# A change to a kernel

A Trainium2 kernel in Tile. Each change is traced through the code before it is run; then its result is given, and at the end why.

## The inputs

From the reference program:

~~~python
D_MODEL = 1024
BATCH = 1
SEQ = 512
DEPTH = 1
CTX_LEN = 256
GRID_W = 64
GLA_HEADS = 4
GLA_DK = 128
GLA_DV = 256
GLA_RANK = 16
GLA_TAU = 16.0
GLA_CHUNK = 64
GLA_QK = GLA_HEADS * GLA_DK
GLA_V = GLA_HEADS * GLA_DV
RET_HEADS = 4
RET_DK = 128
RET_DV = 256
RET_CHUNK = 128
RET_QK = RET_HEADS * RET_DK
RET_V = RET_HEADS * RET_DV
ROPE_BASE = 10000.0
N_GROUPS = 4
EXPERTS_PER_GROUP = 8
N_EXPERTS = N_GROUPS * EXPERTS_PER_GROUP
TOP_K = 2
EXPERT_FF = 256
MOE_BLOCK = 128
NORM_EPS = 1e-6
IN_SPLITS = (GLA_QK, GLA_QK, GLA_V, GLA_V, GLA_RANK, GLA_RANK,
             RET_QK, RET_QK, RET_V, RET_V, D_MODEL, D_MODEL)
IN_WIDTH = sum(IN_SPLITS)
kernel_name = 'hybrid_gla_retention_hmoe_dit_block'
_drawn_inputs = setup_inputs
def setup_inputs(seed: int = 0) -> dict:
    key = jax.random.key(seed)
    ks = jax.random.split(key, 24)
    def nrm(k, shape, scale):
        return jax.random.normal(k, shape, jnp.float32) * scale
    D = D_MODEL
    return {
        'x': nrm(ks[0], (BATCH, SEQ, D), 1.0),
        'c': nrm(ks[1], (BATCH, D), 1.0),
        'ctx': nrm(ks[2], (BATCH, CTX_LEN, D), 1.0),
        'c_ctx': nrm(ks[3], (D,), 1.0),
        'w_ada': nrm(ks[4], (DEPTH, D, 6 * D), D ** -0.5),
        'b_ada': nrm(ks[5], (DEPTH, 6 * D), 0.02),
        'norm_mix': 1.0 + nrm(ks[6], (DEPTH, D), 0.05),
        'norm_ffn': 1.0 + nrm(ks[7], (DEPTH, D), 0.05),
        'w_in': nrm(ks[8], (DEPTH, D, IN_WIDTH), D ** -0.5),
        'gla_lr_w': nrm(ks[9], (DEPTH, 2, GLA_RANK, GLA_QK), GLA_RANK ** -0.5),
        'gla_lr_b': nrm(ks[10], (DEPTH, 2, GLA_QK), 0.1),
        'gla_norm': 1.0 + nrm(ks[11], (DEPTH, GLA_DV), 0.05),
        'w_branch_gla': nrm(ks[12], (DEPTH, GLA_V, D), GLA_V ** -0.5),
        'w_branch_ret': nrm(ks[13], (DEPTH, RET_V, D), RET_V ** -0.5),
        'w_out': nrm(ks[14], (DEPTH, D, D), D ** -0.5),
        'w_router_group': nrm(ks[15], (DEPTH, D, N_GROUPS), D ** -0.5),
        'b_router_group': nrm(ks[16], (DEPTH, N_GROUPS), 0.01),
        'w_router_expert': nrm(ks[17], (DEPTH, D, N_EXPERTS), D ** -0.5),
        'b_router_expert': nrm(ks[18], (DEPTH, N_EXPERTS), 0.01),
        'w_expert_gate': nrm(ks[19], (DEPTH, N_EXPERTS, D, EXPERT_FF), D ** -0.5),
        'w_expert_up': nrm(ks[20], (DEPTH, N_EXPERTS, D, EXPERT_FF), D ** -0.5),
        'w_expert_down': nrm(ks[21], (DEPTH, N_EXPERTS, EXPERT_FF, D), EXPERT_FF ** -0.5),
        'norm_final': 1.0 + nrm(ks[22], (D,), 0.05),
    }
def setup_inputs(seed=0):
    import zlib
    import numpy as np
    out = dict(_drawn_inputs(seed))
    spreads = {}
    factors = {'b_router_group': 5.789, 'b_router_expert': 2.854, 'gla_lr_b': 2.741}
    for name, (base, spread) in spreads.items():
        noise = np.random.default_rng([zlib.crc32(name.encode()), seed]).standard_normal(out[name].shape)
        drawn = base * np.exp(spread * noise) if base else spread * noise
        out[name] = __import__('jax').numpy.asarray(drawn.astype(out[name].dtype))
    for name, factor in factors.items():
        out[name] = (out[name] * factor).astype(out[name].dtype)
    return out
~~~

## The kernel

This version passes the check below. Parts that the changes do not touch are left out, as marked.

~~~python
import math
from contextlib import ExitStack, nullcontext
from functools import partial
import numpy as np
import concourse.bass as bass
import concourse.tile as tile
from concourse import mybir
from concourse._compat import with_exitstack
F32 = mybir.dt.float32
F32R = mybir.dt.float32r
I32 = mybir.dt.int32
U8 = mybir.dt.uint8
U32 = mybir.dt.uint32
AF = mybir.ActivationFunctionType
OP = mybir.AluOpType
PSUM = bass.MemoryType.PSUM
D = 1024
T = 512
TC = 256
NK = 8
H = 4
DK = 128
DV = 256
EPS = 1e-6
# ... lines 25 to 30 stand in the diff
V_C, V_CC, V_NM, V_BA, V_GN, V_LB, V_N, V_N1 = 0, 8, 16, 24, 72, 74, 82, 72
K_ID, K_DM, K_QF, K_QB, K_KD, K_CO, K_SI, K_TR, K_N = 0, 128, 640, 1152, 1664, 1688, 2200, 2712, 2840
# ... lines 33 to 51 stand in the diff
    k[:, K_ID:K_ID + 128] = np.eye(128)
    hh = np.arange(H, dtype=np.float64)
    lf, lb = np.log1p(-2.0 ** (-5.0 - hh)), np.log1p(-2.0 ** (-5.5 - hh))
    s, t = p[:, None].astype(np.float64), p[None, :].astype(np.float64)
# ... lines 56 to 66 left out
    for i, pos in enumerate((tt // 64, tt % 64)):
# ... lines 68 to 84 left out
def kernel_body(ctx: ExitStack, tc: tile.TileContext, io, dbg=None):
    nc = tc.nc
    dbg = dbg or {}
    sb = ctx.enter_context(tc.tile_pool(name="sb", bufs=1))
    ps = ctx.enter_context(tc.tile_pool(name="ps", bufs=1, space=PSUM))
    dram = ctx.enter_context(tc.tile_pool(name="dram", bufs=1, space=bass.MemoryType.DRAM))
    st_x, st_w = ExitStack(), ExitStack()
    px = st_x.enter_context(tc.tile_pool(name="px", bufs=1, side="right", reuse_waits="tile"))
    pw = st_w.enter_context(tc.tile_pool(name="pw", bufs=1, reuse_waits="tile"))
    def t4(shape, name, dt=F32):
        return sb.tile(shape, dt, name=name, tag="s4", bufs=N4)
    def t2(shape, name, dt=F32):
        return pw.tile(shape, dt, name=name, tag="s2", bufs=N2)
    def t1(shape, name, dt=F32):
        return pw.tile(shape, dt, name=name, tag="s1", bufs=N1)
    def small(n, name, bufs=4):
        return sb.tile([128, n], F32, name=name, bufs=bufs)
    def pj(shape=(128, 512)):
        return ps.tile(list(shape), F32, name="pj", bufs=4)
    def sc(shape=(128, 512)):
        return ps.tile(list(shape), F32, name="sc", bufs=4)
    def rsqrt(var, n, name, eng, half=False, plus=None):
        v, y, a = small(n, name + "v"), small(n, name + "y"), small(n, name + "a")
        if plus is None:
            nc.vector.tensor_scalar(v, var, EPS, None, op0=OP.add)
        else:
            nc.vector.scalar_tensor_tensor(v, var, EPS, plus, op0=OP.add, op1=OP.add)
        nc.vector.tensor_scalar(y.bitcast(I32), v.bitcast(I32), -0.5, float(0x5f3759df), op0=OP.mult, op1=OP.add)
        eng.tensor_scalar(v, v, -0.5, None, op0=OP.mult)
        for _ in range(3):
            if n == 1 and eng is nc.vector:
                eng.scalar_tensor_tensor(a, y, y, v, op0=OP.mult, op1=OP.mult)
            else:
                eng.tensor_mul(a, y, y)
                eng.tensor_mul(a, a, v)
            if eng is nc.vector:
                eng.scalar_tensor_tensor(y, a, 1.5, y, op0=OP.add, op1=OP.mult)
            else:
                eng.tensor_scalar(a, a, 1.5, None, op0=OP.add)
                eng.tensor_mul(y, y, a)
# ... lines 125 to 130 stand in the diff
    vT = sb.tile([128, V_N], F32, name="vT")
    def vectors(parts, a, b):
        vecs = t1([b - a, 128], "vecs")
        for name, at, n, q in parts:
            src = io[name]
            q.dma_start(vecs[at - a:at - a + n], bass.AP(tensor=src.tensor, offset=src.offset, ap=[[128, n], [1, 128]]))
        vp = sc()
        nc.tensor.transpose(vp[:, :b - a], vecs, ident[:b - a, :b - a])
        nc.vector.tensor_copy(vT[:, a:b], vp[:, :b - a])
    xin = [t4([128, D], f"xin{i}") for i in range(6)]
    def load_x(r):
        for i in r:
            src = io["x"][0, 128 * i:128 * (i + 1)] if i < 4 else io["ctx"][0, 128 * (i - 4):128 * (i - 3)]
# ... lines 144 to 177 left out
    last = {}
# ... lines 179 to 193 left out
    nc.vector.tensor_scalar(bsc, vT[:, V_BA + 8:V_BA + 16], 1.0, None, op0=OP.add)
    squares_in(range(2, 6))
    for a, b in ((0, 4), (4, 6)):
        va = small(b - a, f"xva{a}")
        nc.vector.tensor_scalar(va, ss[:, a:b], 1.0 / D, None, op0=OP.mult)
        rs = rsqrt(va, b - a, f"xr{a}", nc.vector)
        for i in range(a, b):
            nc.vector.tensor_scalar(xin[i], xin[i], rs[:, i - a:i - a + 1], None, op0=OP.mult)
    xt = {}
    mus = {}
    def modulation(j):
        pr = sc()
        for k, w in enumerate(ada_t.pop(j)):
# ... lines 207 to 213 stand in the diff
        for a in range(2):
            nc.tensor.matmul(pm[:, a], row[:, 128 * a:128 * a + 128], sel, start=(a == 0), stop=True,
                             skip_group_check=True)
        mu = small(4, "mu", 3).rearrange("p (a b) -> p a b", a=2)
        nc.vector.tensor_scalar(mu[:, 0], pm[:, 0], vT[:, V_BA + j:V_BA + j + 1], None, op0=OP.add)
        nc.vector.tensor_scalar(mu[:, 1], pm[:, 1], bsc[:, j:j + 1], vT[:, V_NM + j:V_NM + j + 1],
                                op0=OP.add, op1=OP.mult)
        mus[j] = mu
    def modulated(j, b):
# ... lines 223 to 229 left out
        pt = sc((128, n * 128))
# ... lines 231 to 237 left out
    items = []
# ... lines 239 to 250 left out
    def mm_feat(accs, w, a, first, ks=range(4)):
# ... lines 252 to 262 left out
    def tok_block(src, col, X, with_ctx, done):
        st = {}
# ... lines 265 to 276 left out
    def feat_block(src, col, X, with_ctx, done):
        st = {}
# ... lines 279 to 292 left out
    gens = []
    B = {}
    def gates(pr):
        held, last = [], None
        for h in (2 * pr, 2 * pr + 1):
            bl, bc, ac = [], t2([128, 2, TC], "bc"), t2([128, 2, TC], "ac")
            for d in range(2):
                pl, pc = sc(), sc((128, TC))
                for w in (w2h, w2l):
                    lw = w[:, d, 128 * h:128 * (h + 1)]
                    nc.tensor.matmul(pl, lw, lrT[:, :T], start=(w is w2h), stop=(w is w2l))
                    nc.tensor.matmul(pc, lw, lrT[:, T:], start=(w is w2h), stop=(w is w2l))
                bias = vT[:, V_LB + 4 * d + h:V_LB + 4 * d + h + 1]
                bl.append(t2([128, T], "bl"))
                for p, n, dst, a in ((pl, T, bl[d], t2([128, T], "al")), (pc, TC, bc[:, d], ac[:, d])):
                    nc.vector.tensor_scalar(dst, p, bias, 0.0, op0=OP.add, op1=OP.min)
                    nc.scalar.activation(a, p, AF.Abs, bias=bias)
                    last = nc.scalar.activation(a, a, AF.Exp, scale=-1.0)
                    held.append((d, n, dst, a))
                yield
            B[h] = bl, bc
        for d, n, dst, a in held:
            with tc.issue_after(last.ins):
                nc.scalar.activation(a, a, AF.Ln, bias=1.0)
            nc.gpsimd.tensor_sub(dst, dst, a)
            if d == 0:
                nc.vector.tensor_tensor_scan(dst, smask[:, :n], dst, 0.0, OP.mult, OP.add)
            else:
                nc.vector.tensor_tensor_scan(dst[:, ::-1], smask[:, :n], dst[:, ::-1], 0.0, OP.mult, OP.add)
            yield
# ... lines 323 to 329 left out
    def gla_head(h):
# ... lines 331 to 337 left out
        for i in range(4):
            nc.scalar.activation(e[:, i], bc.rearrange("p d (c t) -> p (d c) t", t=128)[:, i], AF.Exp,
                                 scale=-1.0 / TAU, bias=tt[:, i:i + 1])
        e2 = e.rearrange("p (d c) t -> p d (c t)", d=2)
        nc.vector.tensor_mul(e2, e2, KC[h][:, None, :].to_broadcast([128, 2, TC]))
        pt = sc((128, 4, 128))
# ... lines 344 to 363 left out
        for d in range(2):
            e = t2([128, 3, 128], "ke")
            for i in range(3):
                c = i + d
                nc.scalar.activation(e[:, i], bl[d][:, 128 * c:128 * (c + 1)], AF.Exp,
                                     scale=-1.0 / TAU, bias=tl[:, 4 * d + c:4 * d + c + 1])
# ... lines 370 to 426 left out
        po = [sc((128, 2, 256)) for _ in range(2)]
# ... lines 428 to 437 left out
        rs = rsqrt(s2, 4, "gr", nc.gpsimd, half=True)
# ... lines 439 to 496 left out
        po = [sc((128, 2, 256)) for _ in range(2)]
# ... lines 498 to 507 left out
        rs = rsqrt(mv[:, :, 1], 4, "rr", nc.gpsimd, half=True)
# ... lines 509 to 580 left out
    ada_b = [t4([128, D], f"adab{g}") for g in range(4)]
    def late_ada():
# ... lines 583 to 610 left out
        nc.sync.dma_start(nfb, bass.AP(tensor=io["norm_ffn"].tensor, offset=io["norm_ffn"].offset, ap=[[0, 128], [1, D]]))
        nc.vector.scalar_tensor_tensor(ada_b[2], ada_b[2], 1.0, nfb, op0=OP.add, op1=OP.mult)
# ... lines 613 to 631 left out
    hres = [None] * 4
# ... lines 633 to 675 left out
            return oT[8 * self.br + k][:, self.part]
    for br, (cm, wb) in enumerate(((C_MG, "w_branch_gla"), (C_MR, "w_branch_ret"))):
        for j in range(4):
            feat_block(w_in, cm + 256 * j, XL, False, keep_m(j))
# ... lines 680 to 686 stand in the diff
    nc.gpsimd.memset(rb[:, 4:8], -3.0e38)
    def iota(shape, name, pattern, base=0, mult=0):
        t = sb.tile(shape, F32, name=name)
        nc.gpsimd.iota(t, pattern=pattern, base=base, channel_multiplier=mult, allow_small_or_imprecise_dtypes=True)
        return t
    iot = iota([128, 128], "iot", [[1, 128]])
    tok1 = iota([128, 4, 1], "tok1", [[128, 4], [0, 1]], mult=1)
    blk = iota([128, 9], "blk", [[128, 9]])
    oh = sb.tile([128, 4, 2, 32], F32, name="oh")
    wk = sb.tile([128, 4, 2], F32, name="wk")
    pre = sb.tile([128, 4, 32], F32, name="pre")
# ... lines 698 to 702 left out
    os_ = sb.tile([128, 4, 32], F32, name="os")
# ... lines 704 to 706 left out
    SS, CN = {}, []
# ... lines 708 to 711 left out
    def squares(i, n, w):
        if n == 0:
            SS[i] = small(2, "hss", 4)
        nc.scalar.activation(w, hres[i][:, 512 * n:512 * (n + 1)], AF.Square, scale=1.0 / 32.0,
                             accum_out=SS[i][:, n:n + 1])
    def route_rows(i):
        r, ss, xf = hres[i], SS.pop(i), t4([128, D], "xf")
        hT = t4([128, NK, 128], "hT")
        pl = sc((128, 40))
        for b in range(2):
            pt = sc((128, 4, 128))
# ... lines 723 to 729 left out
        rs = rsqrt(ss[:, 0:1], 1, "xfr", nc.vector, plus=ss[:, 1:2])
# ... lines 731 to 738 left out
        nc.vector.scalar_tensor_tensor(l, pl, rs, rb, op0=OP.mult, op1=OP.add)
# ... lines 740 to 757 left out
    def gate_weights():
        ge, gw, e2, z = (sb.tile([128, 4] + sh, F32, name=n) for n, sh in (("ge", [4]), ("gw", []), ("e2", []), ("z", [])))
        nc.vector.tensor_sub(ge, lg[:, :, 0:4], mg[:, :, 0:1].to_broadcast([128, 4, 4]))
        nc.scalar.activation(ge, ge, AF.Exp)
        nc.vector.tensor_sub(e2, me[:, :, 1], me[:, :, 0])
        nc.scalar.activation(e2, e2, AF.Exp)
        nc.vector.tensor_reduce(gw, ge, axis=AX, op=OP.add)
        nc.vector.scalar_tensor_tensor(z, e2, 1.0, gw, op0=OP.add, op1=OP.mult)
        nc.vector.reciprocal(wk[:, :, 0], z)
        nc.vector.tensor_mul(wk[:, :, 1], wk[:, :, 0], e2)
# ... lines 768 to 779 left out
    def out_tiles(j, a, w):
# ... lines 781 to 783 left out
        for i in range(4):
# ... lines 785 to 792 left out
            add_rows(i, slice(512, 1024), p, w[:, 0])
# ... lines 794 to 796 left out
    n_wo = len(items)
    for j in range(2):
        out_stream(j)
    for j in range(2, 4):
        for a in range(2):
            items.append((wsrc(io["w_out"][0], 512 * a, 512 * a + 512, 256 * j, 256 * j + 256), partial(out_tiles, j, a)))
# ... lines 803 to 815 stand in the diff
        cp = cpos.rearrange("p i k -> p (i k)")
        ge = sb.tile([128, 8, 9], F32, name="cge")
        nc.vector.tensor_tensor(ge, cp[:, :, None].to_broadcast([128, 8, 9]), blk[:, None, :].to_broadcast([128, 8, 9]),
                                OP.is_ge)
        oj = sb.tile([128, 8, 8], F32R, name="oj")
        sm = sb.tile([128, 8], F32, name="sm")
        nc.vector.tensor_reduce(sm, ge[:, :, 1:9], axis=AX, op=OP.add)
        nc.gpsimd.tensor_sub(oj, ge[:, :, 0:8], ge[:, :, 1:9])
        nc.vector.scalar_tensor_tensor(sm, sm, -128.0, cp, op0=OP.mult, op1=OP.add)
        nc.gpsimd.tensor_mul(oj.rearrange("p (i k) j -> p i k j", k=2), oj.rearrange("p (i k) j -> p i k j", k=2),
                             tok1[:, :, :, None].to_broadcast([128, 4, 2, 8]))
        tab = sc((128, 8))
        P = t4([128, 8, 128], "P", F32R)
        for m in range(8):
            nc.vector.tensor_scalar(P[:, m], iot, sm[:, m:m + 1], None, op0=OP.is_equal)
            nc.tensor.matmul(tab, P[:, m], oj[:, m], start=(m == 0), stop=(m == 7))
        last["tok"] = nc.vector.tensor_copy(tokI, tab)
        nc.gpsimd.memset(XS[0][:, :, 1024:], 0.0)
        for j in range(8):
            fetch(j)
        nc.scalar.copy(ctl[:, 0:32], starts[0:1, 0:32])
        nc.scalar.copy(ctl[:, 32:64], cn[0:1, 4])
        nc.scalar.copy(pre, cn[:, 0:4])
# ... lines 839 to 845 stand in the diff
    bno = sb.tile([128, 1], F32, name="bno")
    nc.gpsimd.memset(bno, 0.0)
    pcol = iota([128, 1], "pcol", [[0, 1]], mult=1)
    rowI = sb.tile([128, 8], I32, name="rowI")
    def result_rows():
        t = tot.rearrange("p (a g) -> p g a", g=4)
        y = yst.rearrange("p (a g) -> p g a", g=4)
        w = y4()
        inc, tp = (w[:, a:a + 32].rearrange("p (g a) -> p g a", g=4) for a in (0, 32))
        pos = w[:, 64:192].rearrange("p (i e) -> p i e", i=4)
        row = w[:, 192:448].rearrange("p (i k e) -> p i k e", i=4, k=2)
        nc.vector.tensor_copy(tp, t)
        nc.vector.tensor_tensor_scan(inc.rearrange("p g a -> p (g a)"), ones[:, :32], tp.rearrange("p g a -> p (g a)"),
                                     0.0, OP.mult, OP.add)
# ... lines 860 to 881 stand in the diff
                                OP.is_gt)
        nc.vector.tensor_tensor_scan(cum, ones[:, :96], fl.rearrange("p l e -> p (l e)"), 0.0, OP.mult, OP.add)
        n = sb.tile([1, 1], I32, name="extra")
        nc.vector.tensor_copy(n, cum[0:1, 95:96])
        return nc.values_load(n, min_val=0, max_val=7)
    EX = {}
    def sorted_block(j):
        if j == 0:
            EX[0] = {"x": xk(0)}
        for b in range(2):
            p = sc((128, 4, 128))
            for k in range(4):
                kk = 4 * b + k
                nc.tensor.transpose(p[:, k], XG[j][:, 128 * kk:128 * (kk + 1)], ident)
            o = XS[0][:, 4 * b:4 * b + 4, 128 * j:128 * (j + 1)]
            if j == 0:
                h, l = EX[0]["x"]
                bs = slice(4 * b, 4 * b + 4)
                last[ACT] = nc.scalar.copy(h[:, bs], p)
                last[DVE] = nc.vector.tensor_sub(l[:, bs], p, h[:, bs])
            with after(ACT), after(DVE):
                if b or j == 0:
                    last["xs"] = nc.vector.tensor_copy(o, p)
                else:
                    nc.scalar.copy(o, p)
    IOff = bass.IndirectOffsetOnAxis
    def gather(buf, idx, rows, src=None):
        return nc.gpsimd.indirect_dma_start(out=buf, out_offset=None, in_=xf_d if src is None else src,
                                            in_offset=IOff(ap=idx, axis=0), bounds_check=rows - 1, oob_is_err=False)
    ACT, DVE, STE, SP = (getattr(mybir.EngineType, n) for n in ("Activation", "DVE", "Pool", "SP"))
    STQ = nc.gpsimd
    PM = []
    def after(eng):
        return tc.issue_after(last[eng].ins) if eng in last else nullcontext()
    RING = {}
    def ring(kind, n, size, make):
        r = RING.setdefault(kind, {})
        if n % size not in r:
# ... lines 920 to 926 stand in the diff
        return PM[0].tile([128, D], dt, name="xe", tag=f"xe{e % 2}", bufs=2)
    def xk(e):
        return tuple(xe(e).rearrange("p (k t) -> p k t", t=128) for _ in range(2))
    def take(e):
        with after(ACT), after(DVE):
            s = nc.values_load(ctl[0:1, e:e + 1], engines=[ACT, DVE], min_val=0, max_val=1024)
        x = XS[0][:, :, bass.ds(s, 128)]
        h, l = xk(e)
        last[ACT] = nc.scalar.copy(h, x)
        last[DVE] = nc.vector.tensor_sub(l, x, h)
        EX[e] = {"x": (h, l)}
    def gate_up(e, a, u, w):
        st = EX[e]
        if a == 0 and u == 0:
            st["gu"] = pj((128, 2, 256))
        for k in range(4):
            kk = 4 * a + k
            for n, (xi, wi) in enumerate(P3):
                nc.tensor.matmul(st["gu"][:, u], st["x"][xi][:, kk], w[wi][:, k],
                                 start=(a == 0 and u == 0 and k == 0 and n == 0), stop=(a == 1 and k == 3 and n == 2),
                                 skip_group_check=True)
        if a == 1 and u == 0 and e + 1 < 32:
            take(e + 1)
        if a == 1 and u == 1:
            hid = m1k("hid", e)
# ... lines 952 to 956 left out
    def hidden(e):
        st = EX[e]
        p = sc((128, 2, 128))
        for k in range(2):
            nc.tensor.transpose(p[:, k], st["hid"][:, 128 * k:128 * (k + 1)], ident)
        hh, hl = (m1k(n, e, F32R).rearrange("p (k t) -> p k t", t=128) for n in ("hh", "hl"))
        nc.scalar.copy(hh, p)
        nc.vector.tensor_sub(hl, p, hh)
        st["h"] = hh, hl
    def down_proj(e, n2, w):
        st = EX[e]
        if n2 == 0:
            st["y"] = y4()
        p = pj()
        for k in range(2):
            for n, (xi, wi) in enumerate(P3):
                nc.tensor.matmul(p, st["h"][xi][:, k], w[wi][:, k], start=(k == 0 and n == 0),
                                 stop=(k == 1 and n == 2))
# ... lines 975 to 994 stand in the diff
        last[STE] = sts[-1]
        STS.append(sts)
        del EX[e]
    for e in range(33):
        if e < 32:
            for a in range(2):
                for u, name in enumerate(("w_expert_gate", "w_expert_up")):
                    items.append((wsrc(io[name][0, e], 512 * a, 512 * a + 512, 0, 256), partial(gate_up, e, a, u)))
        if e:
            for n2 in range(2):
                items.append((wsrc(io["w_expert_down"][0, e - 1], 0, 256, 512 * n2, 512 * n2 + 512),
# ... lines 1006 to 1019 stand in the diff
                nc.gpsimd.dma_start(raw, src)
        else:
            last["load"] = nc.sync.dma_start(raw, src)
        raws[n] = raw
    def split_h(n):
        raw = raws[n]
        parts = []
        for a in range(2):
            if n_wo + 4 <= n < n_pre:
                m = n - n_wo - 4
                t = (y4(F32R) if a == 0 else xe(m // 2)).rearrange("p (k c) -> p k c", k=4)
            elif n < n_pre:
                t = t4(list(raw.shape), "wh" if a == 0 else "wl", F32R)
            else:
                t = ring("wh" if a == 0 else "wl", n - n_pre, SM + 1, lambda: t4([128, D], "wh" if a == 0 else "wl", F32R))
                t = t.rearrange("p (k c) -> p k c", k=raw.shape[1])
            parts.append(t)
        nc.scalar.copy(parts[0], raw)
# ... lines 1038 to 1049 stand in the diff
            state[key] += 1
    def pump(steps):
        while steps and gens:
            try:
                next(gens[0])
                steps -= 1
            except StopIteration:
                gens.pop(0)
    items[1:3] = items[2], items[1]
    head = 4
    banks = (pj, pj, pj), (pj, sc)
    upto("loaded", 1, load)
# ... lines 1062 to 1111 left out
    lrs = t4([128, NK, 4, 32], "lrs", F32R)
    for r in range(0, 4, 2):
        nc.scalar.copy(lrs[:, :, r], lrw)
        nc.vector.tensor_sub(lrs[:, :, r + 1], lrw, lrs[:, :, r])
    lrT = px.tile([128, T + TC], F32R, name="lrT")
    w2h, w2l = t4([128, 2, 512], "w2h", F32R), t4([128, 2, 512], "w2l", F32R)
    nc.scalar.copy(w2h, w2)
    nc.gpsimd.tensor_sub(w2l, w2, w2h)
    for X, at, n in ((XL, 0, T), (XC, T, TC)):
        p = pj()
        for k in range(NK):
            for xi in range(2):
                nc.tensor.matmul(p[:, :n], lrs[:, k].rearrange("p r c -> p (r c)"), X[xi][k],
# ... lines 1125 to 1188 stand in the diff
        oe, ol = sb.tile([128, 1], F32, name="oe"), sb.tile([128, 1], F32, name="ol")
        nc.vector.tensor_mul(v, big, iot[:, None, 0:32].to_broadcast([128, 3, 32]))
        nc.vector.tensor_reduce(oe, v.rearrange("p l e -> p (l e)"), axis=AX, op=OP.add)
        nc.vector.tensor_mul(v, big, blk[:, 1:4, None].to_broadcast([128, 3, 32]))
        nc.vector.tensor_reduce(ol, v.rearrange("p l e -> p (l e)"), axis=AX, op=OP.add)
        orw = sb.tile([128, 1], F32, name="orw")
        nc.vector.tensor_mul(v, big, yst[:, None, :].to_broadcast([128, 3, 32]))
        nc.vector.tensor_reduce(orw, v.rearrange("p l e -> p (l e)"), axis=AX, op=OP.add)
        nc.vector.scalar_tensor_tensor(orw, ol, pcol, orw, op0=OP.add, op1=OP.add)
        octl = sb.tile([1, 1], I32, name="octl")
        nc.vector.tensor_copy(octl, oe[0:1])
        e = nc.values_load(octl, min_val=0, max_val=31)
# ... lines 1201 to 1216 left out
        P = t4([128, 8, 128], "P")
# ... lines 1218 to 1226 left out
        xg = t4([128, D], "xg")
# ... lines 1228 to 1244 left out
        hid = t4([128, 256], "hid")
# ... lines 1246 to 1248 left out
        for k in range(2):
            nc.tensor.transpose(p[:, k], hid[:, 128 * k:128 * (k + 1)], ident)
        hT = t4([128, 2, 128], "hoT")
        nc.scalar.copy(hT, p)
        y = t4([128, D], "y")
        for n2 in range(2):
            w = t4([128, 2, 512], "raw")
            nc.sync.dma_start(w, io["w_expert_down"][0, bass.ds(e, 1), :, 512 * n2:512 * (n2 + 1)].rearrange(
                "o (k p) c -> p (o k) c", p=128))
            p = pj()
            for k in range(2):
                nc.tensor.matmul(p, hT[:, k], w[:, k], start=(k == 0), stop=(k == 1))
            cs = slice(512 * n2, 512 * (n2 + 1))
# ... lines 1262 to 1281 stand in the diff
def kernel(**inputs):
    import concourse.bacc as bacc
    from concourse.bass_utils import run_bass_kernel_spmd
    nc = bacc.Bacc("TRN2", target_bir_lowering=False, num_devices=1)
# ... lines 1286 to 1288 left out
    arrays, io = {}, {}
    for n, a in given.items():
        arrays[f"in_{n}"] = a
        io[n] = nc.dram_tensor(f"in_{n}", a.shape, mybir.dt.from_np(a.dtype), kind="ExternalInput").ap()
    io["out"] = nc.dram_tensor("out_0", (1, T, D), F32, kind="ExternalOutput").ap()
# ... lines 1294 to 1297 left out
~~~

## The check

Each version is built for the chip and then run in the instruction-level simulator with its race detector on. The run must end, and the outputs must be finite and agree with the reference within bounds. A version can fail by a data race, a semaphore race, a deadlock, NaN or inf, wrong values, a read of memory that it has not written, or a refusal by the build. The simulator fills memory that was never written with NaN and refuses most reads of bytes that still belong to an earlier tile. Tile gives a tile its slot at its first write; tiles of one tag take their slots in the order in which the code first writes them, while other ready work may be reordered; a deadlock over slots is found when the kernel is built. The race detector takes semaphore waits and drains, with what follows from them, as order. Queue order serves between TensorE's matmuls and transposes, except in the row-tile case below; on another engine it does not order a compute instruction's write after an earlier compute instruction's read, whatever the distance. It also counts as data races, when nothing orders them, two engines on one PSUM bank and 32-partition quadrant, reads included; two matmuls from different row tiles of one tiling mode into one bank and quadrant; and two Pool instructions in which different Q7 cores both read or both write the same 16 partitions, the cores being counted from each operand's start partition. A wait on an engine's compute instruction covers its earlier compute instructions. Most reads of SBUF or PSUM bytes last written under another tensor's name are refused, padding included.

## Change 1, to the kernel above

~~~diff
--- before.py
+++ after.py
@@ -25,6 +25,8 @@
 TAU = 16.0
 RSQ = DK ** -0.5
 NYS = 2 * T + 96
+ZROW = NYS + 128
+EL = 30
 LEVELS = (64, 32, 16, 8, 4, 2, 1)
 C_GQ, C_GK, C_GV, C_GG = 0, 512, 1024, 2048
 C_LR, C_RQ, C_RK, C_RV, C_RG, C_MG, C_MR = 3072, 3104, 3616, 4128, 5152, 6176, 7200
@@ -33,19 +35,20 @@
 N4 = 24
 N2 = 24
 N1 = 9
-NR = 9
-NY = 4
-NS = 3
 NE = 9
-NR = 5
-SM = 4
+NR = 6
+SM = 3
 SB = 3
-CH = 32
+CH = (0, 32, 64, 96, 128)
 PL = (0, 3)
 LC = 3
 ML = (0, 2)
 NG = 3
 PUMP = 5
+ZI = 40
+LP = 4
+HD = 1
+ZP = (0, 1)
 def constants():
     k = np.zeros((128, K_N), np.float32)
     p = np.arange(128)
@@ -125,6 +128,16 @@
         if half:
             eng.tensor_scalar(y, y, 0.5, None, op0=OP.mult)
         return y
+    def rsqrt1(var, name):
+        v, y, a = small(1, name + "v"), small(1, name + "y"), small(1, name + "a")
+        nc.scalar.activation(y, var, AF.Sqrt, bias=eps)
+        nc.vector.tensor_scalar(v, var, EPS, -0.5, op0=OP.add, op1=OP.mult)
+        nc.vector.reciprocal(y, y)
+        nc.vector.scalar_tensor_tensor(a, y, y, v, op0=OP.mult, op1=OP.mult)
+        nc.vector.scalar_tensor_tensor(y, a, 1.5, y, op0=OP.add, op1=OP.mult)
+        return y
+    eps = sb.tile([128, 1], F32, name="eps")
+    nc.gpsimd.memset(eps, EPS)
     idt = sb.tile([128, 128], F32, name="idt")
     nc.scalar.dma_start(idt, io["k_consts"][:, K_ID:K_ID + 128])
     ident = idt
@@ -207,7 +220,7 @@
             for n in range(2):
                 nc.tensor.matmul(pr[:4, :256], scR[:, k].rearrange("p x a -> p (x a)"), w[n],
                                  start=(k == 0 and n == 0), stop=(k == NK - 1 and n == 1), skip_group_check=True)
-        row = sb.tile([4, 256], F32, name="adarow", bufs=2)
+        row = t1([4, 256], "adarow")
         with nullcontext() if j else tc.issue_after(last["sq"].ins):
             (nc.vector.tensor_copy if j else nc.scalar.copy)(row, pr[:4, :256])
         pm = pr[:, 256:260].rearrange("p (a b) -> p a b", a=2)
@@ -680,7 +693,7 @@
         for j in range(4):
             feat_block(io[wb][0], 256 * j, (Branch(br, 0), Branch(br, 1)), False, merge(br, j))
     xf_d = dram.tile([T, D], F32, name="xf_d")
-    ys_d = dram.tile([NYS + 128, D], F32, name="ys_d")
+    ys_d = dram.tile([ZROW + 1, D], F32, name="ys_d")
     wr = sb.tile([128, NK, 40], F32, name="wr")
     rb = sb.tile([128, 40], F32, name="rb")
     nc.gpsimd.memset(wr[:, :, 4:8], 0.0)
@@ -803,13 +816,15 @@
     n_pre = len(items)
     XS = []
     tokI = sb.tile([128, 8], I32, name="tokI")
-    ctl = sb.tile([1, 100], I32, name="ctl")
+    ctl = sb.tile([1, 96], I32, name="ctl")
     yst = sb.tile([128, 32], F32, name="yst")
     gap = iota([128, 4, 8], "gap", [[32, 4], [0, 8]])
     def sort_tokens():
         cn = CN[0]
         nc.vector.tensor_tensor_scan(starts[:, 1:], ones[:, :32], cn[:, 4], 0.0, OP.mult, OP.add)
-        a, b = t4([128, 4, 32], "sta"), t4([128, 4, 2, 32], "stb")
+        st = t4([128, 3, 128], "st")
+        a, b = st[:, 0].rearrange("p (i e) -> p i e", i=4), st[:, 1:].rearrange("p a b -> p (a b)").rearrange(
+            "p (i k e) -> p i k e", i=4, k=2)
         nc.vector.tensor_add(a, cn[:, 0:4], starts[:, None, 0:32].to_broadcast([128, 4, 32]))
         nc.vector.tensor_mul(b, a[:, :, None, :].to_broadcast([128, 4, 2, 32]), oh)
         nc.vector.tensor_reduce(cpos, b, axis=AX, op=OP.add)
@@ -839,7 +854,7 @@
         nc.scalar.copy(tot, cn[:, 4])
     XG = []
     def fetch(j):
-        XG.append(y4() if j < 4 else xe(1, F32) if j < 6 else t4([128, D], "xg"))
+        XG.append(y4() if j < 4 else xe(1, F32) if j < 6 else raw_slot(NE + NR + j - 6))
         last["fetch"] = gather(XG[j], tokI[:, j:j + 1], T)
     fl = sb.tile([128, 3, 32], F32, name="fl")
     cum = sb.tile([128, 96], F32, name="cum")
@@ -860,22 +875,15 @@
         nc.vector.tensor_add(inc, inc, gap)
         nc.vector.tensor_sub(y, inc, tp)
         nc.vector.tensor_copy(ctl[:, 64:96], yst[0:1])
-        nc.vector.tensor_copy(ctl[:, 96:100], inc[0:1, :, 7])
         nc.gpsimd.tensor_add(pos, pre, yst[:, None, :].to_broadcast([128, 4, 32]))
+        pl, at = (w[:, a:a + 8].rearrange("p (i e) -> p i e", e=2) for a in (456, 464))
+        nc.vector.tensor_scalar(at, pos[:, :, EL:], float(ZROW), None, op0=OP.subtract)
+        nc.vector.scalar_tensor_tensor(pl, pre[:, :, EL:], 128.0, at, op0=OP.is_lt, op1=OP.mult)
+        nc.vector.tensor_sub(pos[:, :, EL:], pos[:, :, EL:], pl)
         nc.gpsimd.tensor_mul(row, pos[:, :, None, :].to_broadcast([128, 4, 2, 32]), oh)
         rf = w[:, 448:456]
         nc.vector.tensor_reduce(rf, row.rearrange("p i k e -> p (i k) e"), axis=AX, op=OP.add)
         nc.vector.tensor_copy(rowI, rf)
-        z = y4()[0:32]
-        nc.gpsimd.memset(z, 0.0)
-        zs = []
-        for g in range(3):
-            with after(STE):
-                r = nc.values_load(ctl[0:1, 96 + g:97 + g], engines=[STE], min_val=0, max_val=2 * T + 64)
-            last[STE] = STQ.dma_start(ys_d[bass.ds(r, 32)], z)
-            for o in zs:
-                tc.declare_no_dep(last[STE].ins, o.ins, reason="rows of other groups")
-            zs.append(last[STE])
     STS = []
     def overflow():
         nc.vector.tensor_tensor(fl, tot[:, None, :].to_broadcast([128, 3, 32]), blk[:, 1:4, None].to_broadcast([128, 3, 32]),
@@ -920,7 +928,8 @@
             r[n % size] = make()
         return r[n % size]
     def m1k(name, n, dt=F32):
-        return ring(name, n, 2, lambda: PM[0].tile([128, 256], dt, name=name, tag="m1", bufs=6))
+        return ring(name, n, 1 if name == "hid" else 2,
+                    lambda: PM[0].tile([128, 256], dt, name=name, tag="m1", bufs=5))
     def y4(dt=F32):
         return PM[0].tile([128, D], dt, name="y", tag="y", bufs=4)
     def xe(e, dt=F32R):
@@ -975,20 +984,48 @@
         if n2 == 0 and e + 1 < 32:
             hidden(e + 1)
         cs = slice(512 * n2, 512 * (n2 + 1))
-        nc.vector.tensor_mul(st["y"][:, cs], p, ada_b[3][:, cs])
-        if n2 == 1:
-            if e:
-                store(e - 1)
-            if e == 31:
-                store(e)
+        if e < EL:
+            nc.vector.tensor_mul(st["y"][:, cs], p, ada_b[3][:, cs])
+            if n2 == 1:
+                if e:
+                    store(e - 1)
+                if e == EL - 1:
+                    store(e)
+        else:
+            if n2 == 0:
+                YL[e - EL] = xe(e), xe(e)
+            h, l = YL[e - EL]
+            nc.vector.scalar_tensor_tensor(st["y"][:, cs], p, LS["w"][:, e - EL:e - EL + 1], ada_b[3][:, cs],
+                                           op0=OP.mult, op1=OP.mult)
+            nc.scalar.copy(h[:, cs], st["y"][:, cs])
+            nc.vector.tensor_sub(l[:, cs], st["y"][:, cs], h[:, cs])
+    YL, LS = {}, {}
+    def last_rows():
+        w = y4(F32R).rearrange("p (e i t) -> p e i t", e=2, i=4)
+        wt, we = small(16, "wt", 1).rearrange("p (i k e) -> p i k e", k=2, e=2), small(8, "we", 1)
+        nc.vector.tensor_mul(wt, oh[:, :, :, EL:], wk[:, :, :, None].to_broadcast([128, 4, 2, 2]))
+        nc.vector.tensor_add(we.rearrange("p (i e) -> p i e", e=2), wt[:, :, 0], wt[:, :, 1])
+        pw = sc((128, 2))
+        for e in range(2):
+            pt = sc((128, 4, 128))
+            for i in range(4):
+                hot = wr.rearrange("p k c -> p (k c)")[:, 128 * (i % 2):128 * (i % 2) + 128]
+                nc.vector.tensor_scalar(hot, iot, pre[:, i, EL + e:EL + e + 1],
+                                        os_[:, i, EL + e:EL + e + 1], op0=OP.is_equal, op1=OP.mult)
+                nc.tensor.transpose(pt[:, i], hot, ident)
+                nc.tensor.matmul(pw[:, e:e + 1], hot, we[:, 2 * i + e:2 * i + e + 1],
+                                 start=(e == 0 and i == 0), stop=(e == 1 and i == 3), skip_group_check=True)
+            nc.scalar.copy(w[:, e], pt)
+        LS["w"], LS["T"] = sb.tile([128, 2], F32, name="slotw"), w
+        nc.vector.tensor_copy(LS["w"], pw)
     def store(e):
-        ste, stq = (STE, STQ) if e < 31 else (SP, nc.sync)
-        with after(STE) if e < 31 else tc.issue_after(last["load"].ins):
+        ste, stq = (STE, STQ) if e < EL - 1 else (SP, nc.sync)
+        with after(STE) if e < EL - 1 else tc.issue_after(last["load"].ins):
             s = nc.values_load(ctl[0:1, 64 + e:65 + e], engines=[ste], min_val=0, max_val=NYS)
             c = nc.values_load(ctl[0:1, 32 + e:33 + e], engines=[ste], min_val=0, max_val=512)
         sts = []
-        for q in range(0, 128, CH):
-            d = stq.dma_start(ys_d[bass.ds(s + q, CH)], EX[e]["y"][q:q + CH], cond=c > q)
+        for q, r in zip(CH[:-1], CH[1:]):
+            d = stq.dma_start(ys_d[bass.ds(s + q, r - q)], EX[e]["y"][q:r], cond=c > q)
             for o in sts + [o for l in STS[-3:] for o in l]:
                 tc.declare_no_dep(d.ins, o.ins, reason="rows of other slots")
             sts.append(d)
@@ -1006,14 +1043,18 @@
                               partial(down_proj, e - 1, n2)))
     raws, staged = {}, {}
     state = {"loaded": 0, "split": 0}
+    order = list(range(NG)) + [NE + NR, NE + NR + 1] + list(range(NG, NE + NR))
+    def raw_tile(m):
+        return raw_slot(m if m < NE + NR else order[(m - NE - NR) % (NE + NR + 2)])
+    def raw_slot(s):
+        return ring("raw", s, NE + NR + 2, lambda: PM[0].tile([128, D], F32, name="raw", tag="m4", bufs=NR)
+                    if NE <= s < NE + NR else t4([128, D], "raw"))
     def load(n):
         src = items[n][0]
         if n < n_pre:
             raw = t4([128, src.shape[1], src.shape[2]], "raw")
         else:
-            m = n - n_pre
-            raw = ring("raw", m, NE + NR, lambda: t4([128, D], "raw") if m < NE
-                       else PM[0].tile([128, D], F32, name="raw", tag="m4", bufs=NR))
+            raw = raw_tile(n - n_pre)
             raw = raw.rearrange("p (k c) -> p k c", k=src.shape[1])
         if 0 <= n - n_pre - NE - NR < NG:
             with tc.issue_after(last["fetch"].ins):
@@ -1038,12 +1079,12 @@
         staged[n] = tuple(parts)
     def split_l(n):
         h, l = staged[n]
-        eng = nc.gpsimd if n > n_pre + SB and (n - n_pre) % 6 in PL else nc.vector
+        eng = nc.gpsimd if n > n_pre + SB and (n - n_pre) % 6 in PL and n < len(items) - LP else nc.vector
         return eng.tensor_sub(l, raws.pop(n), h)
     def split(n):
         split_h(n)
         split_l(n)
-    py, st_y = [], ExitStack()
+    py, st_y, st_s = [], ExitStack(), ExitStack()
     def upto(key, n, f):
         while state[key] <= min(n, len(items) - 1):
             f(state[key])
@@ -1125,64 +1166,10 @@
                                  start=(k == 0 and xi == 0), stop=(k == NK - 1 and xi == 1))
         nc.vector.tensor_copy(lrT[:, at:at + n], p[:, :n])
         nc.vector.tensor_sub(lrT[64:128, at:at + n], p[64:128, :n], lrT[64:128, at:at + n])
-    ada = late_ada()
-    gens.append(gates(0))
-    n_mr = n_wo - 8
-    for i in range(head - 2, len(items)):
-        if i == len(items) - 8:
-            with tc.issue_after(last[DVE].ins):
-                extra = overflow()
-            nfin = ring("raw", len(items) - n_pre, NE + NR, None)
-            nc.scalar.dma_start(nfin, bass.AP(tensor=io["norm_final"].tensor, offset=io["norm_final"].offset,
-                                              ap=[[0, 128], [1, D]]))
-        if i == n_mr:
-            st_x.close()
-            py.append(st_y.enter_context(tc.tile_pool(name="py", bufs=1, side="right", reuse_waits="tile")))
-        if i == n_wo - 4:
-            for j in range(4):
-                hres[j] = t4([128, D], "hres")
-                nc.scalar.dma_start(hres[j], io["x"][0, 128 * j:128 * (j + 1)])
-        if i == n_wo:
-            st_w.close()
-            PM.append(ctx.enter_context(tc.tile_pool(name="pm", bufs=1, reuse_waits="tile")))
-        if i < n_pre:
-            upto("loaded", min(i + 4 if i < n_wo else i + 5, n_pre - 1), load)
-            upto("split", min(i + 2 if i < n_wo else i + 3, n_pre - 1), split)
-            if i >= n_wo + 2:
-                upto("loaded", n_pre + NE + NR - 1, load)
-        if i == n_pre:
-            st_y.close()
-            XS.append(ctx.enter_context(tc.tile_pool(name="pxs", bufs=1, side="right", reuse_waits="tile")).tile(
-                [128, NK, 1152], F32, name="XS"))
-            with tc.issue_after(last["route"].ins):
-                for n in range(i, i + SB):
-                    split_h(n)
-            sort_tokens()
-            with tc.issue_after(last["tok"].ins):
-                for n in range(i, i + SB):
-                    first = split_l(n)
-                gate_weights()
-            state["split"] = i + SB
-            with tc.issue_after(first.ins):
-                sorted_block(0)
-        if i >= n_pre:
-            upto("split", i + SM, split)
-            upto("loaded", i + NE + NR + SM, load)
-        if i >= head:
-            items[i][1](staged.pop(i))
-            if i == n_pre:
-                for j in range(1, 4):
-                    sorted_block(j)
-            elif i == n_pre + 1:
-                for j in range(4, 8):
-                    sorted_block(j)
-                with tc.issue_after(last["xs"].ins):
-                    result_rows()
-            if i < n_pre:
-                pump(PUMP)
-                if i >= 12:
-                    next(ada, None)
-    with tc.For_i(0, extra, 1) as b:
+    def overflow_block(po):
+        def t4(shape, name, dt=F32):
+            big = math.prod(shape[1:]) == D
+            return po.tile(shape, dt, name=name, tag="b4" if big else name, bufs=8 if big else 1)
         nc.vector.tensor_scalar(bno, bno, 1.0, None, op0=OP.add)
         big, v = (t4([128, 3, 32], n) for n in ("big", "bigv"))
         nc.vector.scalar_tensor_tensor(big, cum.rearrange("p (l e) -> p l e", l=3), bno, fl, op0=OP.is_equal, op1=OP.mult)
@@ -1262,20 +1249,129 @@
             nc.vector.tensor_mul(y[:, cs], p, ada_b[3][:, cs])
         nc.gpsimd.indirect_dma_start(out=ys_d, out_offset=IOff(ap=orow, axis=0), in_=y, in_offset=None,
                                      bounds_check=NYS - 1, oob_is_err=False)
-    Y = []
-    for i in range(4):
-        Y.append((t4([128, D], "ya"), t4([128, D], "yb")))
-        for k in range(2):
-            gather(Y[i][k], rowI[:, 2 * i + k:2 * i + k + 1], NYS, ys_d[0:NYS])
-    for i, (ya, yb) in enumerate(Y):
-        s1 = small(1, "fs")
-        nc.vector.scalar_tensor_tensor(ya, ya, wk[:, i, 0:1], hres[i], op0=OP.mult, op1=OP.add)
-        nc.vector.scalar_tensor_tensor(ya, yb, wk[:, i, 1:2], ya, op0=OP.mult, op1=OP.add)
-        nc.scalar.activation(yb, ya, AF.Square, scale=1.0 / 32.0, accum_out=s1)
-        rs = rsqrt(s1, 1, "fr", nc.vector)
-        nc.gpsimd.tensor_mul(hres[i], ya, nfin)
-        nc.scalar.activation(ya, hres[i], AF.Copy, scale=rs)
-        nc.sync.dma_start(io["out"][0, 128 * i:128 * (i + 1)], ya)
+    def gather_results(pool, tag="y"):
+        y = []
+        for i in range(4):
+            y.append(tuple(pool.tile([128, D], F32, name=f"y{i}{k}", tag=tag, bufs=8) for k in range(2)))
+            for k in range(2):
+                g = gather(y[i][k], rowI[:, 2 * i + k:2 * i + k + 1], ZROW + 1, ys_d)
+                if i == k == 0:
+                    for o in [o for l in STS[-4:] for o in l]:
+                        tc.add_manual_dep(g.ins, o.ins.name, mybir.DependencyInfo(
+                            mybir.DependencyClass.Sync, mybir.DependencyReason.DATA), reason="rows of all slots")
+        return y
+    def results(Y):
+        P = {}
+        def combine(i, n, e):
+            cs = slice(512 * n, 512 * (n + 1))
+            if e == 0:
+                P[i, n] = sc() if i < 2 else pj()
+                if i >= HD:
+                    nc.tensor.matmul(P[i, n], ident, hres[i][:, cs], start=True, stop=False)
+            for x in YL[e]:
+                nc.tensor.matmul(P[i, n], LS["T"][:, e, i], x[:, cs], start=(i < HD and e == 0 and x is YL[e][0]),
+                                 stop=(e == 1 and x is YL[e][1]))
+        for i in range(4):
+            for e in range(2):
+                for n in range(2):
+                    combine(i, n, e)
+        for i, (ya, yb) in enumerate(Y):
+            s1 = small(1, "fs")
+            if i < HD:
+                nc.vector.scalar_tensor_tensor(ya, ya, wk[:, i, 0:1], hres[i], op0=OP.mult, op1=OP.add)
+                nc.vector.scalar_tensor_tensor(ya, yb, wk[:, i, 1:2], ya, op0=OP.mult, op1=OP.add)
+            for n in range(2):
+                cs = slice(512 * n, 512 * (n + 1))
+                if i < HD:
+                    nc.vector.tensor_add(ya[:, cs], ya[:, cs], P[i, n])
+                else:
+                    nc.vector.scalar_tensor_tensor(ya[:, cs], ya[:, cs], wk[:, i, 0:1], P[i, n], op0=OP.mult, op1=OP.add)
+            if i >= HD:
+                nc.vector.scalar_tensor_tensor(ya, yb, wk[:, i, 1:2], ya, op0=OP.mult, op1=OP.add)
+            nc.scalar.activation(yb, ya, AF.Square, scale=1.0 / 32.0, accum_out=s1)
+            rs = rsqrt1(s1, "fr")
+            if i in ZP:
+                nc.gpsimd.tensor_mul(yb, ya, nfin)
+                nc.scalar.activation(ya, yb, AF.Copy, scale=rs)
+            else:
+                nc.vector.scalar_tensor_tensor(ya, ya, rs, nfin, op0=OP.mult, op1=OP.mult)
+            nc.sync.dma_start(io["out"][0, 128 * i:128 * (i + 1)], ya)
+    ada = late_ada()
+    gens.append(gates(0))
+    n_mr = n_wo - 8
+    for i in range(head - 2, len(items)):
+        if i == len(items) - 8:
+            with tc.issue_after(last[DVE].ins):
+                extra = overflow()
+            nfin = raw_tile(len(items) - n_pre)
+            nc.scalar.dma_start(nfin, bass.AP(tensor=io["norm_final"].tensor, offset=io["norm_final"].offset,
+                                              ap=[[0, 128], [1, D]]))
+        if i == n_mr:
+            st_x.close()
+            py.append(st_y.enter_context(tc.tile_pool(name="py", bufs=1, side="right", reuse_waits="tile")))
+        if i == ZI:
+            zero = t4([128, D], "zero")
+            nc.gpsimd.memset(zero, 0.0)
+            for r in range(0, ZROW + 1, 128):
+                n = min(128, ZROW + 1 - r)
+                nc.scalar.dma_start(ys_d[r:r + n], zero[:n])
+        if i == n_wo - 4:
+            for j in range(4):
+                hres[j] = t4([128, D], "hres")
+                nc.scalar.dma_start(hres[j], io["x"][0, 128 * j:128 * (j + 1)])
+        if i == n_wo:
+            st_w.close()
+            PM.append(ctx.enter_context(tc.tile_pool(name="pm", bufs=1, reuse_waits="tile")))
+        if i < n_pre:
+            upto("loaded", min(i + 4 if i < n_wo else i + 5, n_pre - 1), load)
+            upto("split", min(i + 2 if i < n_wo else i + 3, n_pre - 1), split)
+            if i >= n_wo + 2:
+                upto("loaded", n_pre + NE + NR - 1, load)
+        if i == n_pre:
+            st_y.close()
+            XS.append(st_s.enter_context(tc.tile_pool(name="pxs", bufs=1, side="right", reuse_waits="tile")).tile(
+                [128, NK, 1152], F32, name="XS"))
+            with tc.issue_after(last["route"].ins):
+                for n in range(i, i + SB):
+                    split_h(n)
+            sort_tokens()
+            with tc.issue_after(last["tok"].ins):
+                for n in range(i, i + SB):
+                    first = split_l(n)
+                gate_weights()
+            state["split"] = i + SB
+            with tc.issue_after(first.ins):
+                sorted_block(0)
+        if i >= n_pre:
+            upto("split", i + SM, split)
+            upto("loaded", n_pre + NE + NR + NG - 1 if i < n_pre + 2 else i + NE + NR + 2 + SM, load)
+        if i == len(items) - 24:
+            with after(DVE):
+                last_rows()
+        if i == len(items) - 4:
+            st_s.close()
+            st_f = ExitStack()
+            pf = st_f.enter_context(tc.tile_pool(name="pf", bufs=1, side="right", reuse_waits="tile"))
+            Y = gather_results(pf)
+        if i >= head:
+            items[i][1](staged.pop(i))
+            if i == n_pre:
+                for j in range(1, 4):
+                    sorted_block(j)
+            elif i == n_pre + 1:
+                for j in range(4, 8):
+                    sorted_block(j)
+                with tc.issue_after(last["xs"].ins):
+                    result_rows()
+            if i < n_pre:
+                pump(PUMP)
+                if i >= 12:
+                    next(ada, None)
+    results(Y)
+    st_f.close()
+    with tc.tile_pool(name="po", bufs=1, side="right") as po, tc.For_i(0, extra, 1):
+        overflow_block(po)
+        results(gather_results(po, "b4"))
 _INS = ['x', 'c', 'ctx', 'c_ctx', 'w_ada', 'b_ada', 'norm_mix', 'norm_ffn', 'w_in', 'gla_lr_w', 'gla_lr_b',
         'gla_norm', 'w_branch_gla', 'w_branch_ret', 'w_out', 'w_router_group', 'b_router_group',
         'w_router_expert', 'b_router_expert', 'w_expert_gate', 'w_expert_up', 'w_expert_down', 'norm_final']
~~~

### Trace

1. Hunks in order.
 - Constants: `ZROW = 1120+128 = 1248`, `EL = 30`, `NR` 5 to 6, `SM` 4 to 3, `CH` a tuple.
 - `rsqrt1` and `eps` are added; `adarow` moves to tag `s1`.
 - `ys_d` becomes 1249 rows; `ctl` has 96 columns; `st` merges `sta` and `stb`.
 - `fetch` takes raw slots 15 and 16.
 - `result_rows` sends rows of experts 30 and 31 to `ZROW`; the gap zeroing goes.
 - `hid` gets one slot, `m1` five.
 - `down_proj` keeps experts 30 and 31 on chip in `YL`; `last_rows` is added; `store` ends at 29.
 - The raw ring has 17 slots in a permuted order.
 - The overflow block uses pool `po`; results are gathered early into `pf` and combined by matmul.

2. Are all rows of `ys_d` written before the gather? `range(0, 1249, 128)` gives r = 0, 128, ..., 1152; the last has n = 97, ending at 1249. A store reaches at most row 1120+128-1 = 1247, and the overflow scatter is bounded by `NYS - 1`, so row 1248 stays zero. The zero DMAs and the stores write one tracked DRAM tile and no `declare_no_dep` names the zero DMAs. The removed gap zeroing is covered.

3. Redirected rows. `pl` and `at` use w columns 456:464 and 464:472, clear of `rf` at 448:456. For `pre < 128`, pos - (pos - 1248) = 1248; otherwise pos stays. The gather bound is `ZROW + 1 - 1` = 1248, so the row is in range. For experts 30 and 31 only the rows past 128 come from `ys_d`, where the overflow block puts them. Nothing is counted twice.

4. Raw ring. `order` = [0,1,2,15,16,3,...,14].
 - m = 15, 16, 17 take slots 0, 1, 2, whose items are split by the `SB` block before that load. m = 18, 19 take 15, 16; at i = n_pre and n_pre+1 loading stops at m = 17, so these come after `sorted_block(6)` and `(7)` are traced.
 - m = 20 takes slot 3, m = 31 slot 14, m = 32 slot 0. At a middle trip i the load reaches i+20, over item i+3, which `upto("split", i + SM, split)` has just split.
 - At the end m = 192 (`nfin`) takes the slot of m = 175, split long before item 184.
 - The wh/wl rings have 4 slots: split i+3 reuses the slot of i-1, already consumed in code order.

5. Do the `s4` tiles fit 24 slots? Steady state: raw 9+2, wh/wl 8, `hres` 4, `ada_b[3]` 1, total 24. At the sort: raw 9, wh 3, `st`, `P`, XG 2, wl 3, hres 4, ada 1, also 24. The fourth wh/wl pair needs `st` and `P` to be freed; their readers are the vector ops and tab matmuls, traced before it. No cycle appears. The occupancy at i = 40, when `zero` takes a slot, rests on omitted lines.

6. Tags `m1`, `y`, `xe`. `m1`: hid 1, hh 2, hl 2 makes 5. `hidden(e)` runs in `down_proj(e-1, 0)`, before `gate_up(e+1)` rewrites hid. `last_rows` at len-24 (expert 28) holds one `y` slot to the end; the other three carry y27, y28, y29. y30 can follow y27, whose store is traced at `down_proj(28, 1)`; y31 follows y28. `YL[0]` takes both `xe0` slots after gate_up(30), and `YL[1]` both `xe1` after gate_up(31). No later `take` wants them.

7. `last_rows` arithmetic. `hot[token, slot]` is 1 where pre equals the slot and `os_` selects; the definition of `os_` is left out. The scratch is `wr`, read earlier by the router and tracked under its own name. `pw` column 1 begins with start=False after column 0's start. The Trainium skill's PSUM page says a first_mm clears the bits of the whole bank on its quadrants, so the later first write overwrites. The transposes go to other `sc` tiles, each in its own bank. `w` is copied as 0/1 F32R, exact. `wt` is 4*2*2 = 16 columns and `we` is 8.

8. Combine. lhsT `T[:, e, i]` is [slot, token] and the rhs is weighted h, then l. For i = 0 the group starts at e = 0 with h and `hres` is added by Vector; for i = 1..3 the `ident` matmul starts it with `hres`. Each P has its own bank: four `sc`, four `pj`. Every Vector combine has at most one PSUM input, as the PSUM page requires. Unused slots multiply finite rows by zero. `hres` is no longer overwritten, so the second call in the loop sees it intact.

9. `rsqrt1`: y = 1/sqrt(var+eps), v = -0.5(var+EPS), y(1.5 + y*y*v) is a Newton step. `eps` is memset at the top. Sqrt is followed by the Vector reciprocal, legal on [128,1].

10. Does a gather race with stores? Items len-4 onward are down(30) and down(31); `store(28)` and `store(29)` are traced at len-9, so all stores precede the gathers. Store e drops its order only against e-1, e-2, e-3, so e still waits on e-4. The first gather has Sync edges to `STS[-4:]`, stores 26 to 29, which reach every older one. Could a later gather overtake the first? All are Pool instructions with reads of the same DRAM tile, so each carries its own tracked dependence on the writes, and in code order they follow the first one's wait. This closes unless the scheduler reorders them and its history holds only part of the writers, which the lines do not show.

11. Groups 32 rows apart: experts e and e+4 share a group, and a padded chunk of e spills into e+4's rows. The wait from e+4 to e remains. Experts 30 and 31 come last in their groups, so their absence uncovers only rows that nobody gathers.

12. Space. `pf` is 8*4096 = 32768 bytes, inside XS's 8*1152*4 = 36864, freed at len-4 after `take(31)`. In `po`, b4 is 32768, big/bigv 768, hid and hoT 2048: 35584 plus omitted names. `pm` grows by 4096 - 1024, sb loses about 2 KiB with `adarow`. The total cannot be formed.

13. Does the loop order scatter before gather? Scatter and gather name the same `ys_d`, so the read follows, and the eight `b4` gathers wait for the block's tiles. Each trip rewrites `out` with more overflow rows, the last trip complete. With extra = 0 the first `results(Y)` stands. The manual edges there point to stores before the loop, as tracked reads of `hres` do; the builder's handling is not printed.

14. Weighing: no certain fault was found. The riskiest new access is the early gather of `ys_d` while stores may be in flight, closed by the edges to `STS[-4:]` and the e-4 chain. Residual risks are a race among later gathers and space in `po`. The forecast is that the check passes.

Verdict before the run: it passes the check (chance of passing: 77 in 100).

### Result

The version passed the check.

## Why change 1 passed

A near version deadlocked:

~~~text
DeadlockException: Deadlock detected!
Tile hot_11686 (needed by I-11687, InstTensorScalarPtr from kernel.py::1010) is waiting for a slot of tag 'hot' (without tag= or offset=, a tile's tag is its name) of pool 'sb' (bufs=2); all of that tag's slots are held by hot_11678, hot_11682.
Tile raw_8091 (needed by I-8092, InstDMACopy from kernel.py::1059) is waiting for a slot of tag 's4' of pool 'sb' (bufs=24); all of that tag's slots are held by adab3_175, hres_6964, hres_6966, hres_6968, hres_6970, raw_7255, raw_7257, raw_7259, raw_7261, raw_7263, raw_7265, raw_7267, raw_7269, raw_7271, raw_7273, raw_8089, wh_7844, wh_7847, wh_7850, wh_7956, wl_7845, wl_7848, wl_7851, wl_7957.
[cut]
~~~

From that version to this one (the hunks that bear on the fault; 7 others are left out):

~~~diff
--- before.py
+++ after.py
@@ -36,9 +36,9 @@
 N2 = 24
 N1 = 9
-NE = 10
-NR = 5
+NE = 9
+NR = 6
 SM = 3
 SB = 3
-CH = 32
+CH = (0, 32, 64, 96, 128)
 PL = (0, 3)
 LC = 3
@@ -823,5 +823,7 @@
         cn = CN[0]
         nc.vector.tensor_tensor_scan(starts[:, 1:], ones[:, :32], cn[:, 4], 0.0, OP.mult, OP.add)
-        a, b = t4([128, 4, 32], "sta"), t4([128, 4, 2, 32], "stb")
+        st = t4([128, 3, 128], "st")
+        a, b = st[:, 0].rearrange("p (i e) -> p i e", i=4), st[:, 1:].rearrange("p a b -> p (a b)").rearrange(
+            "p (i k e) -> p i k e", i=4, k=2)
         nc.vector.tensor_add(a, cn[:, 0:4], starts[:, None, 0:32].to_broadcast([128, 4, 32]))
         nc.vector.tensor_mul(b, a[:, :, None, :].to_broadcast([128, 4, 2, 32]), oh)
@@ -853,5 +855,5 @@
     XG = []
     def fetch(j):
-        XG.append(y4() if j < 4 else xe(1, F32) if j < 6 else t4([128, D], "xg"))
+        XG.append(y4() if j < 4 else xe(1, F32) if j < 6 else raw_slot(NE + NR + j - 6))
         last["fetch"] = gather(XG[j], tokI[:, j:j + 1], T)
     fl = sb.tile([128, 3, 32], F32, name="fl")
@@ -1007,5 +1010,5 @@
             pt = sc((128, 4, 128))
             for i in range(4):
-                hot = sb.tile([128, 128], F32, name="hot", bufs=2)
+                hot = wr.rearrange("p k c -> p (k c)")[:, 128 * (i % 2):128 * (i % 2) + 128]
                 nc.vector.tensor_scalar(hot, iot, pre[:, i, EL + e:EL + e + 1],
                                         os_[:, i, EL + e:EL + e + 1], op0=OP.is_equal, op1=OP.mult)
@@ -1043,5 +1046,6 @@
     order = list(range(NG)) + [NE + NR, NE + NR + 1] + list(range(NG, NE + NR))
     def raw_tile(m):
-        s = m if m < NE + NR else order[(m - NE - NR) % (NE + NR + 2)]
+        return raw_slot(m if m < NE + NR else order[(m - NE - NR) % (NE + NR + 2)])
+    def raw_slot(s):
         return ring("raw", s, NE + NR + 2, lambda: PM[0].tile([128, D], F32, name="raw", tag="m4", bufs=NR)
                     if NE <= s < NE + NR else t4([128, D], "raw"))
~~~

The place most likely to break is tag `s4` with `N4 = 24`. Ring tiles are rewritten rather than reallocated, so they keep their slots while later trips still use them. In steady state this version needs `ada_b[3]` 1, `hres` 4, raw 9 + 2, and wh/wl 2 × (`SM` + 1) = 8, which makes exactly 24.

The near version had `NE = 10`, so the same sum is 25. Its message lists the 24 holders: `adab3_175`, four hres, ten raw plus `raw_8089`, four wh and four wl. `raw_8091`, the twelfth s4 raw, finds no slot. `NE = 9` with `NR = 6` keeps 15 + 2 raw buffers and moves one to tag `m4`.

The hunk for `st` also lowers the count at the sort: one slot in place of `sta` and `stb`. The hunk for `raw_slot(NE + NR + j - 6)` places XG 6 and 7 in the two extra raw slots; they count two at the sort either way, but the later raws then need no new slots.

The `hot` line is likely a consequence: `last_rows` is traced much later, and two `hot` tiles wait for TensorE readers, probably behind the stalled load. Here `hot` lies in `wr`, so it needs no slot. That change alone was not run.

The deciding rule, that a tile waits until a slot of its tag is free, comes from the message.

The trace in hindsight. Step 5 decided it: raw 9+2, wh/wl 8, hres 4 and ada 1 add to 24, the limit itself. Step 4's ring order and step 6's counts recount correctly (5 `m1` slots; `y30` follows `y27`).



Step 14 called the early gather of `ys_d` the riskiest access, while the near version broke on step 5's count.

Doubts the pass settles for the simulator: the slot for `zero` at i = 40 (step 5, left-out lines), the definition of `os_` (step 7), the order of later gathers (step 10, partly a guess), the space in `po` (step 12) and that the manual edges in the loop build (step 13; no printed line shows whether a trip of the loop ran). How a chip would order those gathers is not run.

To carry over. When a change resizes rings that share one slot tag, add every tile that stays live in steady state, the extra ring members included, and compare the sum with that tag's `bufs`.
